# A change to a kernel

A Trainium2 kernel in Tile. Each change is traced through the code before it is run; then its result is given, and at the end why.

## The inputs

From the reference program:

~~~python
D_MODEL = 2048
BATCH = 1
SEQ = 256
DEPTH = 1
MLA_HEADS = 16
Q_LORA_RANK = 512
KV_LORA_RANK = 512
QK_NOPE_DIM = 128
QK_ROPE_DIM = 64
V_HEAD_DIM = 128
ROPE_THETA = 10000.0
Q_BLOCK = 128
SSD_EXPAND = 2
SSD_D_INNER = SSD_EXPAND * D_MODEL
SSD_HEAD_DIM = 64
SSD_HEADS = SSD_D_INNER // SSD_HEAD_DIM
SSD_GROUPS = 8
SSD_STATE = 128
SSD_CONV = 5
SSD_CHUNK = 128
SSD_CONV_DIM = SSD_D_INNER + 2 * SSD_GROUPS * SSD_STATE
FFN_DIM = 5632
FFN_CONV = 3
EPS = 1e-6
IN_WIDTHS = (Q_LORA_RANK, KV_LORA_RANK, QK_ROPE_DIM,
             SSD_D_INNER, SSD_CONV_DIM, SSD_HEADS, SSD_HEADS,
             D_MODEL, D_MODEL)
IN_DIM = sum(IN_WIDTHS)
IN_SPLITS = [int(v) for v in np.cumsum(IN_WIDTHS)[:-1]]
kernel_name = "bidir_hybrid_mla_ssd_convffn"
~~~

The reference program's inputs, by name, type and shape:

~~~text
x: float32 [1, 256, 2048]
positions: int32 [1, 256]
norm_mix_w: float32 [1, 2048]
w_in: float32 [1, 2048, 15552]
q_norm_w: float32 [1, 512]
w_uq: float32 [1, 512, 3072]
kv_norm_w: float32 [1, 512]
w_ukv: float32 [1, 512, 4096]
w_o_attn: float32 [1, 2048, 2048]
ssd_conv_w: float32 [1, 5, 6144]
ssd_conv_b: float32 [1, 6144]
a_log_fwd: float32 [1, 64]
a_log_bwd: float32 [1, 64]
dt_bias_fwd: float32 [1, 64]
dt_bias_bwd: float32 [1, 64]
ssd_d: float32 [1, 64]
ssd_norm_w: float32 [1, 4096]
w_o_ssd: float32 [1, 4096, 2048]
w_out: float32 [1, 2048, 2048]
norm_ffn_w: float32 [1, 2048]
ffn_w_up: float32 [1, 2048, 11264]
ffn_conv_w: float32 [1, 3, 11264]
ffn_conv_b: float32 [1, 11264]
ffn_w_down: float32 [1, 5632, 2048]
norm_final_w: float32 [2048]
~~~

## The kernel

This version passes the check below.

~~~python
import numpy as np
from contextlib import ExitStack
import concourse.bass as bass
import concourse.tile as tile
from concourse import mybir
from concourse._compat import with_exitstack
F32 = mybir.dt.float32
F32R = mybir.dt.float32r
I32 = mybir.dt.int32
AF = mybir.ActivationFunctionType
ALU = mybir.AluOpType
AX = mybir.AxisListType
P = 128
S = 256
D = 2048
KD = D // P
H_MLA = 16
G = 8
NFF = 44
EPS = 1e-6
QSCALE = (128 + 64) ** -0.5
_VEC = [("nmix", 16), ("qn", 4), ("kvn", 4), ("cw", 240), ("cb", 48), ("dtb", 1), ("alog", 1),
        ("dsk", 32), ("ssdn", 32), ("nffn", 16), ("fcw", 264), ("fcb", 88), ("nfin", 16)]
VOFF, _o = {}, 0
for _n, _k in _VEC:
    VOFF[_n] = _o
    _o += _k
NVEC = _o
C_ID, C_U, C_L, C_PERM, C_INVF, C_SGN = 0, 128, 256, 384, 512, 513
NCONST = 514
class Job:
    def __init__(self, src, nb, mm, evac):
        self.src, self.nb, self.mm, self.evac = src, nb, mm, evac
        self.sides, self.post = [], []
@with_exitstack
def tile_bidir_hybrid_layer(ctx: ExitStack, tc, xT, pos, vec, cst, w_in, w_r, w_v, w_qk, w_oa,
                            w_os, w_out, w_up, w_dn, out, RAWB=3, HB=5, NPG=28, NP1=24):
    nc = tc.nc
    cp = ctx.enter_context(tc.tile_pool(name="cp", bufs=1))
    wp = ctx.enter_context(tc.tile_pool(name="wp", bufs=1))
    pp = ctx.enter_context(tc.tile_pool(name="pp", bufs=1))
    gps = ctx.enter_context(tc.tile_pool(name="gps", bufs=4, space=bass.MemoryType.PSUM))
    sps = ctx.enter_context(tc.tile_pool(name="sps", bufs=4, space=bass.MemoryType.PSUM))
    dr = ctx.enter_context(tc.tile_pool(name="dr", bufs=1, space=bass.MemoryType.DRAM))
    act, dve, pe = nc.scalar, nc.vector, nc.tensor
    def page(shape, dt=F32, name="pg"):
        return pp.tile(shape, dt, tag="pg", bufs=NPG, name=name)
    def p1(shape=(P, S), dt=F32, name="p1"):
        return pp.tile(list(shape), dt, tag="p1", bufs=NP1, name=name)
    def gpsum(shape):
        return gps.tile(shape, F32, tag="g", name="g")
    def spsum(shape):
        return sps.tile(shape, F32, tag="s", name="s")
    def f32(ap):
        return ap.bitcast(F32)
    V = cp.tile([P, NVEC], F32, name="V")
    CT = cp.tile([P, NCONST], F32, name="CT")
    nc.scalar.dma_start(V[:, :16], vec[:, :16])
    xpg = []
    def load_x(q):
        t = page([P, 4, S], name=f"x{q}")
        nc.sync.dma_start(t, xT[:, 4 * q:4 * q + 4, :])
        xpg.append(t)
    ones = cp.tile([P, P], F32, name="ones")
    dve.memset(ones, 1.0)
    epsc = cp.tile([P, 1], F32, name="epsc")
    dve.memset(epsc, EPS)
    def vcol(name, i=0):
        o = VOFF[name] + i
        return V[:, o:o + 1]
    ident, U, L, PERM = (CT[:, o:o + P] for o in (C_ID, C_U, C_L, C_PERM))
    jobs = []
    raws = {}
    halves = []
    def load(i):
        if i >= len(jobs) or i in raws:
            return
        j = jobs[i]
        t = wp.tile([P, 16, P], F32, tag="raw", bufs=RAWB, name="raw")
        raws[i] = t
        if i == 0:
            for h in range(2):
                load_x(2 * h)
                nc.sync.dma_start(t[:, 8 * h:8 * h + 8, :], j.src[:, 8 * h:8 * h + 8, :])
                load_x(2 * h + 1)
        else:
            nc.sync.dma_start(t[:, :j.nb, :], j.src)
    hl = {}
    hptr = [0]
    def split_to(n):
        while hptr[0] < min(n, len(halves)):
            i, h, nb = halves[hptr[0]]
            r = raws[i][:, 8 * h:8 * h + nb, :]
            wh = wp.tile([P, 8, P], F32R, tag="wh", bufs=HB, name="wh")
            wl = wp.tile([P, 8, P], F32R, tag="wl", bufs=HB, name="wl")
            act.activation(wh[:, :nb, :], r, AF.Copy)
            dve.tensor_sub(wl[:, :nb, :], r, f32(wh[:, :nb, :]))
            hl[hptr[0]] = (wh, wl)
            hptr[0] += 1
    def mm3(ps, wH, wL, xH, xL, first, last):
        pe.matmul(ps, lhsT=wH, rhs=xH, start=first, stop=False)
        pe.matmul(ps, lhsT=wH, rhs=xL, start=False, stop=False)
        pe.matmul(ps, lhsT=wL, rhs=xH, start=False, stop=last)
    def dense(src, nb, get, evac, cell=None, k0=0, ktot=None):
        cell = {} if cell is None else cell
        ktot = nb if ktot is None else ktot
        def mm(h, n, wh, wl):
            if k0 == 0 and h == 0:
                cell["ps"] = gpsum([P, S])
            for b in range(n):
                k = k0 + 8 * h + b
                xh, xl = get(k)
                mm3(cell["ps"], wh[:, b, :], wl[:, b, :], xh, xl, k == 0, k == ktot - 1)
        def ev():
            if k0 + nb == ktot:
                evac(cell["ps"])
        j = Job(src, nb, mm, ev)
        jobs.append(j)
        return j
    def token_sums(accs):
        ss = spsum([P, 2])
        for c in range(2):
            for i, a in enumerate(accs):
                pe.matmul(ss[:, c:c + 1], lhsT=a[:, c * P:(c + 1) * P], rhs=ones[:, :1], start=i == 0,
                          stop=i == len(accs) - 1)
        return ss
    def rsqrt_tok(ss, n):
        r = cp.tile([P, 2], F32, tag="rt", bufs=3, name="rtok")
        act.activation(r, ss, AF.Sqrt, scale=1.0 / n, bias=epsc)
        dve.reciprocal(r, r)
        return r
    def spread(r):
        dg = p1((P, 2, P), name="dg")
        ps = spsum([P, S])
        for c in range(2):
            dve.tensor_scalar(dg[:, c, :], ident, r[:, c:c + 1], None, ALU.mult)
            pe.matmul(ps[:, c * P:(c + 1) * P], lhsT=ones, rhs=dg[:, c, :], start=True, stop=True)
        return ps
    def rsqrt_of(accs, n, name):
        ps = spread(rsqrt_tok(token_sums(accs), n))
        r = p1(name=name)
        act.activation(r, ps, AF.Copy)
        return r
    nHL, xHL, r_x = {}, {}, {}
    def emit_xw(q):
        hi, lo = page([P, 4, S], F32R, name="xH"), page([P, 4, S], F32R, name="xL")
        for k in range(4):
            x, w = xpg[q][:, k, :], vcol("nmix", 4 * q + k)
            act.activation(hi[:, k, :], x, AF.Identity, scale=w)
            dve.scalar_tensor_tensor(lo[:, k, :], x, w, f32(hi[:, k, :]), ALU.mult, ALU.subtract)
        xHL[q] = (hi, lo)
    def emit_xsq():
        acc = page([P, 4, S], name="xacc")
        act.activation(acc, xpg[0], AF.Square)
        for q in range(1, 4):
            sq = page([P, 4, S], name="xsq")
            act.activation(sq, xpg[q], AF.Square)
            dve.tensor_add(acc, acc, sq)
        dve.tensor_add(acc[:, 0:2, :], acc[:, 0:2, :], acc[:, 2:4, :])
        r_x["acc"] = acc
    def emit_xr():
        acc = r_x.pop("acc")
        r_x["t"] = rsqrt_tok(token_sums([acc[:, 0, :], acc[:, 1, :]]), D)
        ps = spread(r_x["t"])
        r_x["r"] = p1(name="r_x")
        act.activation(r_x["r"], ps, AF.Copy)
    def emit_n(q):
        hi, lo = page([P, 4, S], F32R, name="nH"), page([P, 4, S], F32R, name="nL")
        for k in range(4):
            x = xpg[q][:, k, :]
            dve.scalar_tensor_tensor(x, x, vcol("nmix", 4 * q + k), r_x["r"], ALU.mult, ALU.mult)
        act.activation(hi, xpg[q], AF.Copy)
        dve.tensor_sub(lo, xpg[q], f32(hi))
        nHL[q] = (hi, lo)
    def getx(k):
        hi, lo = xHL[k // 4]
        return hi[:, k % 4, :], lo[:, k % 4, :]
    def getn(k):
        hi, lo = nHL[k // 4]
        return hi[:, k % 4, :], lo[:, k % 4, :]
    rot = {}
    def emit_rope_tables():
        cosT = rot["c"] = p1(name="cosT")
        sinT = rot["s"] = p1(name="sinT")
        pi_ = p1(dt=I32, name="posi")
        nc.scalar.dma_start(pi_, pos.broadcast_to([P, S]))
        a = p1(name="ang")
        k = p1(name="angk")
        kh = p1(name="angkh")
        dve.tensor_copy(a, pi_)
        dve.tensor_scalar(a, a, CT[:, C_INVF:C_INVF + 1], None, ALU.mult)
        MAGIC = 12582912.0
        dve.tensor_scalar(k, a, float(np.float32(1.0 / (2 * np.pi))), MAGIC, ALU.mult, ALU.add)
        dve.tensor_scalar(k, k, MAGIC, None, ALU.subtract)
        dve.tensor_scalar(kh, k, 1.0 / 2048.0, MAGIC, ALU.mult, ALU.add)
        dve.tensor_scalar(kh, kh, MAGIC, 2048.0, ALU.subtract, ALU.mult)
        dve.tensor_sub(k, k, kh)
        rest = 2 * np.pi
        for bits in (9, 21, 33):
            c = float(np.floor(rest * 2.0 ** bits) / 2.0 ** bits)
            rest -= c
            for t in (kh, k):
                dve.scalar_tensor_tensor(a, t, -c, a, ALU.mult, ALU.add)
        lim = float(np.nextafter(np.float32(np.pi), np.float32(0)))
        dve.tensor_scalar(a, a, lim, -lim, ALU.min, ALU.max)
        act.activation(sinT, a, AF.Sin)
        act.activation(cosT, a, AF.Sin, scale=0.5)
        dve.tensor_mul(cosT, cosT, cosT)
        dve.tensor_scalar(cosT, cosT, -2.0, 1.0, ALU.mult, ALU.add)
        dve.tensor_scalar(sinT, sinT, CT[:, C_SGN:C_SGN + 1], None, ALU.mult)
    def rope(q, oH, oL):
        sw = spsum([P, S])
        pe.matmul(sw, lhsT=PERM, rhs=q, start=True, stop=True)
        t = p1(name="rt")
        dve.tensor_mul(t, sw, rot["s"])
        dve.tensor_mul(q, q, rot["c"])
        dve.tensor_add(t, t, q)
        act.activation(oH, t, AF.Copy)
        dve.tensor_sub(oL, t, f32(oH))
    lat = {}
    def lat_evac(which, m):
        def ev(ps):
            if m == 0:
                lat[which] = page([P, 4, S], name=which)
                lat[which + "s"] = p1(name=which + "s")
            sq = lat[which + "s"] if m == 0 else p1(name="sq1")
            act.activation(lat[which][:, m, :], ps, AF.Copy)
            act.activation(sq, ps, AF.Square)
            if m:
                dve.tensor_add(lat[which + "s"], lat[which + "s"], sq)
        return ev
    def lat_norm(which, wname):
        u = cp.tile([P, 2], F32, tag="rt", bufs=3, name="u")
        dve.tensor_mul(u, token_sums([lat[which + "s"]]), r_x["t"])
        dve.tensor_mul(u, u, r_x["t"])
        v = rsqrt_tok(u, 512)
        dve.tensor_mul(v, v, r_x["t"])
        ps = spread(v)
        r = p1(name="r_" + which)
        act.activation(r, ps, AF.Copy)
        t = lat[which]
        for k in range(4):
            dve.scalar_tensor_tensor(t[:, k, :], t[:, k, :], vcol(wname, k), r, ALU.mult, ALU.mult)
        hi, lo = page([P, 4, S], F32R, name="latH"), page([P, 4, S], F32R, name="latL")
        act.activation(hi, t, AF.Copy)
        dve.tensor_sub(lo, t, f32(hi))
        lat[which + "HL"] = (hi, lo)
    dts = {}
    dtok = p1((P, 2, P), name="dtok")
    acs = p1((P, 2, P), name="acs")
    wsuf = cp.tile([P, 2, 64], F32, name="wsuf")
    nea = cp.tile([P, 1], F32, name="nea")
    acsD = dr.tile([2, P, P], F32, name="acsD")
    def dt_evac(ps):
        v = p1(name="dtv")
        dve.tensor_scalar(v, ps, vcol("dtb"), None, ALU.add)
        dts["v"] = v
    def dt_softplus():
        v = dts["v"]
        act.activation(nea, vcol("alog"), AF.Exp)
        e, t, t2, o = p1(name="e"), p1(name="t"), p1(name="t2"), p1(name="o")
        act.activation(e, v, AF.Abs)
        act.activation(e, e, AF.Exp, scale=-1.0)
        dve.tensor_scalar(t, e, 2.0, None, ALU.add)
        dve.reciprocal(t, t)
        dve.tensor_mul(t, t, e)
        dve.tensor_mul(t2, t, t)
        n = 9
        dve.tensor_scalar(o, t2, 2.0 / (2 * n + 1), 2.0 / (2 * n - 1), ALU.mult, ALU.add)
        for k in range(n - 2, -1, -1):
            dve.tensor_mul(o, o, t2)
            dve.tensor_scalar(o, o, 2.0 / (2 * k + 1), None, ALU.add)
        dve.tensor_mul(o, o, t)
        dve.scalar_tensor_tensor(o, v, 0.0, o, ALU.max, ALU.add)
        dts["dt"] = o
        a = p1(name="a")
        dve.tensor_scalar(a, o, nea, -1.0, ALU.mult, ALU.mult)
        dts["a"] = a
    def dt_tokens():
        ps = spsum([P, 2, S])
        for i, nm in enumerate(("dt", "a")):
            for c in range(2):
                pe.transpose(ps[:, i, c * P:(c + 1) * P], dts[nm][:, c * P:(c + 1) * P], ident)
        at = p1((P, 2, P), name="atok")
        act.activation(dtok, ps[:, 0, :].rearrange("p (c h) -> p c h", c=2), AF.Copy)
        act.activation(at, ps[:, 1, :].rearrange("p (c h) -> p c h", c=2), AF.Copy)
        dts["at"] = at
    def dt_cumsum():
        at = dts["at"]
        ps = spsum([P, 2, P])
        tot = spsum([P, 2, 64])
        for c in range(2):
            pe.matmul(ps[:, c, :64], lhsT=U, rhs=at[:, c, :64], start=True, stop=True)
            pe.matmul(ps[:, c, 64:], lhsT=L, rhs=at[:, c, 64:], start=True, stop=True)
            pe.matmul(tot[:, c, :], lhsT=ones, rhs=at[:, c, 64 * c:64 * c + 64], start=True, stop=True)
        act.activation(acs, ps, AF.Copy)
        w = p1((P, 2, 64), name="w")
        for c in range(2):
            h = slice(64 * c, 64 * c + 64)
            dve.tensor_sub(w[:, c, :], tot[:, c, :], acs[:, c, h])
        act.activation(w, w, AF.Exp)
        for c in range(2):
            h = slice(64 * c, 64 * c + 64)
            dve.tensor_mul(wsuf[:, c, :], w[:, c, :], dtok[:, c, h])
    def dt_rows():
        ps = spsum([P, 2, P])
        for c in range(2):
            pe.transpose(ps[:, c, :], acs[:, c, :], ident)
        row = p1((P, 2, P), name="row")
        act.activation(row, ps, AF.Copy)
        for c in range(2):
            nc.sync.dma_start(acsD[c], row[:, c, :])
    qk, vv, rp, oT = {}, {}, {}, {}
    kr = {}
    def kr_evac(ps):
        t = p1(name="krf")
        act.activation(t, ps, AF.Copy)
        dts["krf"] = t
    def kr_rope():
        kr[0], kr[1] = p1(dt=F32R, name="krH"), p1(dt=F32R, name="krL")
        rope(dts["krf"], kr[0], kr[1])
    def r_job(i):
        hi, lo = lat["qHL"]
        cell = {}
        def mm(h, n, wh, wl):
            ps = gpsum([P, 2, S])
            cell[h] = ps
            for b in range(2):
                for k in range(4):
                    mm3(ps[:, b, :], wh[:, 4 * b + k, :], wl[:, 4 * b + k, :], hi[:, k, :], lo[:, k, :],
                        k == 0, k == 3)
            t = page([P, 2, S], name="rf")
            act.activation(t, ps, AF.Copy)
            cell["f", h] = t
        def ev():
            pass
        def ro():
            for h in range(2):
                t = page([P, 2, 2, S], F32R, name="rp")
                for b in range(2):
                    rope(cell["f", h][:, b, :], t[:, 0, b, :], t[:, 1, b, :])
                rp[2 * i + h] = t
        j = Job(w_r[i], 16, mm, ev)
        jobs.append(j)
        return j, ro
    def v_job(i):
        hi, lo = lat["kvHL"]
        cell = {}
        def mm(h, n, wh, wl):
            if h == 0:
                cell["ps"] = [gpsum([P, 512]), gpsum([P, 512])]
            wH = wh.rearrange("p (k b) m -> p k (b m)", k=2)
            wL = wl.rearrange("p (k b) m -> p k (b m)", k=2)
            for t in range(2):
                ts = slice(t * P, (t + 1) * P)
                for kk in range(2):
                    k = 2 * h + kk
                    ps = cell["ps"][t]
                    pe.matmul(ps, lhsT=hi[:, k, ts], rhs=wH[:, kk, :], start=k == 0, stop=False)
                    pe.matmul(ps, lhsT=hi[:, k, ts], rhs=wL[:, kk, :], start=False, stop=False)
                    pe.matmul(ps, lhsT=lo[:, k, ts], rhs=wH[:, kk, :], start=False, stop=k == 3)
        def ev():
            vh, vl = page([P, 2, 512], F32R, name="vh"), page([P, 2, 512], F32R, name="vl")
            for t in range(2):
                act.activation(vh[:, t, :], cell["ps"][t], AF.Copy)
                dve.tensor_sub(vl[:, t, :], cell["ps"][t], f32(vh[:, t, :]))
            vv[i] = (vh, vl)
        j = Job(w_v[i], 16, mm, ev)
        jobs.append(j)
        return j
    def qk_job(i):
        def mm(h, n, wh, wl):
            hi, lo = lat["qHL" if h == 0 else "kvHL"]
            ps = gpsum([P, 2, S])
            for b in range(2):
                for k in range(4):
                    mm3(ps[:, b, :], wh[:, 4 * b + k, :], wl[:, 4 * b + k, :], hi[:, k, :], lo[:, k, :],
                        k == 0, k == 3)
            t = page([P, 2, 2, S], F32R, name="qk")
            act.activation(t[:, 0], ps, AF.Copy)
            dve.tensor_sub(t[:, 1], ps, f32(t[:, 0]))
            qk[i, h] = t
        j = Job(w_qk[i], 16, mm, lambda: None)
        jobs.append(j)
        return j
    att = {}
    def att1(h):
        q, k = qk[h // 2, 0], qk[h // 2, 1]
        b = h % 2
        r = rp[h // 4]
        rb, ro = (h // 2) % 2, 64 * (h % 2)
        ps = spsum([P, 2, S])
        for c in range(2):
            cs = slice(c * P, (c + 1) * P)
            mm3(ps[:, c, :], q[:, 0, b, cs], q[:, 1, b, cs], k[:, 0, b, :], k[:, 1, b, :], True, False)
            mm3(ps[:, c, :], r[ro:ro + 64, 0, rb, cs], r[ro:ro + 64, 1, rb, cs],
                kr[0][ro:ro + 64, :], kr[1][ro:ro + 64, :], False, True)
        m = cp.tile([P, 6], F32, tag="sm", bufs=4, name="sm")
        dve.tensor_reduce(m[:, 0:2], ps, AX.X, ALU.max)
        dve.tensor_scalar(m[:, 0:2], m[:, 0:2], -QSCALE, None, ALU.mult)
        p = page([P, 2, S], name="p")
        for c in range(2):
            act.activation(p[:, c, :], ps[:, c, :], AF.Exp, bias=m[:, c:c + 1], scale=QSCALE,
                           accum_out=m[:, 2 + c:3 + c])
        dve.reciprocal(m[:, 4:6], m[:, 2:4])
        for c in range(2):
            dve.tensor_scalar(p[:, c, :], p[:, c, :], m[:, 4 + c:5 + c], None, ALU.mult)
        att[h] = p
    def att2(h):
        p = att.pop(h)
        ps = spsum([P, 2, S])
        for kb in range(2):
            for c in range(2):
                pe.transpose(ps[:, kb, c * P:(c + 1) * P], p[:, c, kb * P:(kb + 1) * P], ident)
        t = page([P, 2, 2, S], F32R, name="pT")
        act.activation(t[:, 0], ps, AF.Copy)
        dve.tensor_sub(t[:, 1], ps, f32(t[:, 0]))
        att[h, "T"] = t
    def att3(h):
        t = att.pop((h, "T"))
        vh, vl = vv[h // 4]
        d = slice((h % 4) * P, (h % 4) * P + P)
        ps = spsum([P, S])
        for kb in range(2):
            mm3(ps, vh[:, kb, d], vl[:, kb, d], t[:, 0, kb, :], t[:, 1, kb, :], kb == 0, kb == 1)
        if h % 2 == 0:
            oT[h // 2] = page([P, 2, 2, S], F32R, name="oT")
        o = oT[h // 2]
        act.activation(o[:, 0, h % 2, :], ps, AF.Copy)
        dve.tensor_sub(o[:, 1, h % 2, :], ps, f32(o[:, 0, h % 2, :]))
    def geto(k):
        return oT[k // 2][:, 0, k % 2, :], oT[k // 2][:, 1, k % 2, :]
    ta, ts_ = {}, {}
    def gate_evac(store, m):
        def ev(ps):
            if m % 4 == 0:
                store[m // 4] = page([P, 4, S], name="gate")
            act.activation(store[m // 4][:, m % 4, :], ps, AF.Tanh, scale=0.5)
        return ev
    mixD = dr.tile([4, P, 4, S], F32, name="mixD")
    def oa_evac(m):
        def ev(ps):
            t = ta[m // 4]
            dve.scalar_tensor_tensor(t[:, m % 4, :], t[:, m % 4, :], 1.0, ps, ALU.add, ALU.mult)
            if m % 4 == 3:
                nc.sync.dma_start(mixD[m // 4], t)
        return ev
    class Grp:
        pass
    grp = [Grp() for _ in range(G)]
    ypg = {}
    ssd_ss = {}
    def conv5(ps, cb, o):
        act.activation(o, ps, AF.Identity, scale=vcol("cw", 2 * 48 + cb), bias=vcol("cb", cb))
        for k, a, b in ((0, slice(2, S), slice(0, S - 2)), (1, slice(1, S), slice(0, S - 1)),
                        (3, slice(0, S - 1), slice(1, S)), (4, slice(0, S - 2), slice(2, S))):
            dve.scalar_tensor_tensor(o[:, a], ps[:, b], vcol("cw", k * 48 + cb), o[:, a], ALU.mult, ALU.add)
        act.activation(o, o, AF.Silu)
    def bc_evac(g, which):
        def ev(ps):
            o = p1(name="bcf")
            conv5(ps, (32 if which == "B" else 40) + g, o)
            hi, lo = p1(dt=F32R, name="bcH"), p1(dt=F32R, name="bcL")
            act.activation(hi, o, AF.Copy)
            dve.tensor_sub(lo, o, f32(hi))
            setattr(grp[g], which, (hi, lo))
        return ev
    def x_evac(g, j):
        def ev(ps):
            if j == 0:
                grp[g].x = page([P, 4, S], name="xs")
            conv5(ps, 4 * g + j, grp[g].x[:, j, :])
        return ev
    def z_evac(g, j):
        def ev(ps):
            if j == 0:
                grp[g].z = page([P, 4, S], name="sz")
            act.activation(grp[g].z[:, j, :], ps, AF.Silu)
        return ev
    def ssd_load(g):
        q = grp[g]
        q.F, q.B_ = {}, {}
        for c in range(2):
            for d, st in ((0, q.F), (1, q.B_)):
                st[c] = page([P, 8, P], name="FB")
                r0 = 64 * d + 8 * g
                nc.sync.dma_start(st[c], acsD[c:c + 1, r0:r0 + 8, :].broadcast_to([P, 8, P]))
    def ssd_decay(g, c):
        q = grp[g]
        F, B = q.F[c], q.B_[c]
        if c == 0:
            q.pr = page([P, 4, S], name="pr")
        for hh in range(2):
            hs = slice(64 * hh, 64 * hh + 64)
            act.activation(q.pr[hs, :, c * P:(c + 1) * P], (B if c == 0 else F)[hs, hh::2, :], AF.Exp)
        for h in range(8):
            i = 8 * g + h
            dve.tensor_scalar(F[:, h, :], F[:, h, :], acs[:, c, i:i + 1], None, ALU.subtract)
            dve.scalar_tensor_tensor(F[:, h, :], B[:, h, :], acs[:, c, 64 + i:65 + i], F[:, h, :],
                                     ALU.subtract, ALU.min)
        act.activation(F, F, AF.Exp)
    def ssd_cb(g):
        q = grp[g]
        ps = spsum([P, 2, S])
        for c in range(2):
            cs = slice(c * P, (c + 1) * P)
            mm3(ps[:, c, :], q.B[0][:, cs], q.B[1][:, cs], q.C[0], q.C[1], True, True)
        v = ps.rearrange("p c (d l) -> p (c d) l", d=2)
        q.cU, q.cL, q.cX = p1((P, 2, P), name="cU"), p1((P, 2, P), name="cL"), p1((P, 2, P), name="cX")
        diag = v[:, 0::3, :]
        dve.tensor_tensor(q.cU, diag, U.unsqueeze(1).broadcast_to([P, 2, P]), ALU.mult)
        dve.tensor_tensor(q.cL, diag, L.unsqueeze(1).broadcast_to([P, 2, P]), ALU.mult)
        act.activation(q.cX, v[:, 1:3, :], AF.Copy)
    def ssd_p(g, c):
        q = grp[g]
        B = q.B_[c]
        for h in range(8):
            i = 8 * g + h
            dve.tensor_scalar(B[:, h, :], q.cL[:, c, :], dtok[:, c, 64 + i:65 + i], None, ALU.mult)
            dve.scalar_tensor_tensor(B[:, h, :], q.cU[:, c, :], dtok[:, c, i:i + 1], B[:, h, :],
                                     ALU.mult, ALU.add)
    def ssd_g(g, c):
        q = grp[g]
        dve.tensor_mul(q.F[c], q.F[c], q.B_[c])
    def ssd_xt(g):
        q = grp[g]
        q.xt = page([P, 2, 512], name="xt")
        q.xw = page([P, 2, 512], name="xw")
        for c in range(2):
            ps = spsum([P, 512])
            for j in range(4):
                pe.transpose(ps[:, j * P:(j + 1) * P], q.x[:, j, c * P:(c + 1) * P], ident)
            act.activation(q.xt[:, c, :], ps, AF.Copy)
            dve.tensor_tensor(q.xw[:, c, :].rearrange("p (h d) -> p h d", h=8),
                              ps.rearrange("p (h d) -> p h d", h=8),
                              wsuf[:, c, 8 * g:8 * g + 8].unsqueeze(2).broadcast_to([P, 8, 64]), ALU.mult)
    def ssd_y(g, j0):
        q = grp[g]
        if j0 == 0:
            ypg[g] = page([P, 4, S], name="y")
        px, ps = spsum([P, 2, S]), spsum([P, 2, S])
        for b in range(2):
            j = j0 + b
            js = slice(j * P, (j + 1) * P)
            for c in range(2):
                pe.matmul(px[:, b, c * P:(c + 1) * P], lhsT=q.xw[:, 1 - c, js], rhs=q.cX[:, 1 - c, :],
                          start=True, stop=True)
            for c in range(2):
                for hh in range(2):
                    h = 2 * j + hh
                    pe.matmul(ps[64 * hh:64 * hh + 64, b, c * P:(c + 1) * P],
                              lhsT=q.xt[:, c, h * 64:h * 64 + 64], rhs=q.F[c][:, h, :], start=True, stop=True)
        t = page([P, 2, S], name="yx")
        dve.tensor_mul(t, px, q.pr[:, j0:j0 + 2, :])
        y = ypg[g][:, j0:j0 + 2, :]
        for b in range(2):
            dve.scalar_tensor_tensor(y[:, b, :], q.x[:, j0 + b, :], vcol("dsk", 4 * g + j0 + b), ps[:, b, :],
                                     ALU.mult, ALU.add)
        dve.tensor_add(y, y, t)
    def ssd_fin(g, j0):
        y = ypg[g][:, j0:j0 + 2, :]
        dve.tensor_mul(y, y, grp[g].z[:, j0:j0 + 2, :])
        if g == 0 and j0 == 0:
            ssd_ss["a"] = page([P, 2, S], name="ssacc")
            act.activation(ssd_ss["a"], y, AF.Square)
        else:
            sq = page([P, 2, S], name="sq")
            act.activation(sq, y, AF.Square)
            dve.tensor_add(ssd_ss["a"], ssd_ss["a"], sq)
    yHL = {}
    r_ssd = {}
    def ssd_r():
        r_ssd["r"] = rsqrt_of([ssd_ss["a"][:, b, :] for b in range(2)], 4096, "r_ssd")
    def ssd_split(g):
        for b in range(2):
            t = page([P, 2, 2, S], F32R, name="yHL")
            for j in range(2):
                k = 2 * b + j
                w = vcol("ssdn", 4 * g + k)
                act.activation(t[:, 0, j, :], ypg[g][:, k, :], AF.Identity, scale=w)
                dve.scalar_tensor_tensor(t[:, 1, j, :], ypg[g][:, k, :], w, f32(t[:, 0, j, :]),
                                         ALU.mult, ALU.subtract)
            yHL[2 * g + b] = t
    def gety(k):
        return yHL[k // 2][:, 0, k % 2, :], yHL[k // 2][:, 1, k % 2, :]
    mixS, mHL = {}, {}
    def mix_load(q):
        mixS[q] = page([P, 4, S], name="mixS")
        nc.sync.dma_start(mixS[q], mixD[q])
    def os_evac(m):
        def ev(ps):
            t = ts_[m // 4][:, m % 4, :]
            o = p1(name="ms")
            dve.tensor_mul(o, ps, r_ssd["r"])
            dve.scalar_tensor_tensor(o, t, 1.0, o, ALU.add, ALU.mult)
            dve.tensor_add(o, o, mixS[m // 4][:, m % 4, :])
            if m % 2 == 0:
                mHL[m // 2] = page([P, 2, 2, S], F32R, name="mHL")
            hi, lo = mHL[m // 2][:, 0, m % 2, :], mHL[m // 2][:, 1, m % 2, :]
            act.activation(hi, o, AF.Copy)
            dve.tensor_sub(lo, o, f32(hi))
        return ev
    def getm(k):
        return mHL[k // 2][:, 0, k % 2, :], mHL[k // 2][:, 1, k % 2, :]
    hp, hHL = {}, {}
    ssh = p1(name="ssh")
    def x_load(q):
        hp[q] = page([P, 4, S], name="h")
        nc.sync.dma_start(hp[q], xT[:, 4 * q:4 * q + 4, :])
    def sumsq(acc, v, first):
        if first:
            act.activation(acc, v, AF.Square)
        else:
            sq = p1(name="sqh")
            act.activation(sq, v, AF.Square)
            dve.tensor_add(acc, acc, sq)
    def wo_evac(m):
        def ev(ps):
            h = hp[m // 4][:, m % 4, :]
            dve.scalar_tensor_tensor(h, ps, 0.5, h, ALU.mult, ALU.add)
            if m % 2 == 0:
                hHL[m // 2] = page([P, 2, 2, S], F32R, name="hHL")
            hi, lo = hHL[m // 2][:, 0, m % 2, :], hHL[m // 2][:, 1, m % 2, :]
            w = vcol("nffn", m)
            act.activation(hi, h, AF.Identity, scale=w)
            dve.scalar_tensor_tensor(lo, h, w, f32(hi), ALU.mult, ALU.subtract)
            sumsq(ssh, h, m == 0)
        return ev
    def geth(k):
        return hHL[k // 2][:, 0, k % 2, :], hHL[k // 2][:, 1, k % 2, :]
    r_ffn = {}
    def ffn_r():
        r_ffn["r"] = rsqrt_of([ssh], D, "r_ffn")
    gv, aHL = {}, {}
    def conv3(ps, cb):
        u, o = p1(name="u"), p1(name="uc")
        dve.tensor_mul(u, ps, r_ffn["r"])
        act.activation(o, u, AF.Identity, scale=vcol("fcw", 88 + cb), bias=vcol("fcb", cb))
        for k, a, b in ((0, slice(1, S), slice(0, S - 1)), (2, slice(0, S - 1), slice(1, S))):
            dve.scalar_tensor_tensor(o[:, a], u[:, b], vcol("fcw", k * 88 + cb), o[:, a], ALU.mult, ALU.add)
        return o
    def gate_ev(m):
        def ev(ps):
            o = conv3(ps, m)
            act.activation(o, o, AF.Silu)
            gv[m] = o
        return ev
    def val_ev(m):
        def ev(ps):
            o = conv3(ps, NFF + m)
            dve.tensor_mul(o, o, gv.pop(m))
            if m % 2 == 0:
                aHL[m // 2] = page([P, 2, 2, S], F32R, name="aHL")
            hi, lo = aHL[m // 2][:, 0, m % 2, :], aHL[m // 2][:, 1, m % 2, :]
            act.activation(hi, o, AF.Copy)
            dve.tensor_sub(lo, o, f32(hi))
        return ev
    ssf = p1(name="ssf")
    fin = {}
    def dn_evac(m, last):
        def ev(ps):
            h = hp[m // 4][:, m % 4, :]
            dve.tensor_add(h, h, ps)
            if last:
                if m < 15:
                    sumsq(ssf, h, m == 0)
                else:
                    fin["sq"] = p1(name="sqf")
                    act.activation(fin["sq"], h, AF.Square)
                act.activation(h, h, AF.Identity, scale=vcol("nfin", m))
        return ev
    def final():
        r = spread(rsqrt_tok(token_sums([ssf, fin["sq"]]), D))
        rb = r.unsqueeze(1)
        for q in range(4):
            for k in range(0, 4, 2):
                h = hp[q][:, k:k + 2, :]
                dve.tensor_tensor(h, rb.broadcast_to([P, 2, S]), h, ALU.mult)
                if q == 3 or k:
                    a = k if q == 3 else 0
                    nc.sync.dma_start(out[:, 4 * q + a:4 * q + k + 2, :], hp[q][:, a:k + 2, :])
    win_i = [0]
    def win(evac, get=getn):
        j = dense(w_in[win_i[0]], 16, get, evac)
        win_i[0] += 1
        return j
    late = []
    def at(slot, fn, *a):
        late.append((slot, lambda: fn(*a)))
    for m in range(4):
        win(lat_evac("q", m), getx)
    for m in range(4):
        win(lat_evac("kv", m), getx)
    win(kr_evac)
    win(dt_evac)
    at(1, emit_xsq)
    at(2, emit_xr)
    at(3, emit_rope_tables)
    for q in range(4):
        at(4 + q, emit_n, q)
    at(6, lat_norm, "q", "qn")
    at(10, lat_norm, "kv", "kvn")
    at(10, kr_rope)
    at(24, dt_softplus)
    at(26, dt_tokens)
    at(28, dt_cumsum)
    at(30, dt_rows)
    ga = [0]
    def ga_job():
        win(gate_evac(ta, ga[0]))
        ga[0] += 1
    def defer(maker, src, i):
        cell = {}
        def mm(*a):
            if "j" not in cell:
                n = len(jobs)
                r = maker(i)
                cell["j"] = r
                del jobs[n:]
            j = cell["j"][0] if isinstance(cell["j"], tuple) else cell["j"]
            j.mm(*a)
        def ev():
            j = cell["j"][0] if isinstance(cell["j"], tuple) else cell["j"]
            j.evac()
        jobs.append(Job(src[i], 16, mm, ev))
        return cell
    def R(i):
        s = len(jobs)
        c = defer(r_job, w_r, i)
        at(s + 2, lambda: c["j"][1]())
    def Vj(i):
        defer(v_job, w_v, i)
    def QK(i):
        s = len(jobs)
        defer(qk_job, w_qk, i)
        for b in range(2):
            at(s + 2 + b, att1, 2 * i + b)
            at(s + 3 + b, att2, 2 * i + b)
            at(s + 4 + b, att3, 2 * i + b)
    for it in "g g R0 V0 QK0 g QK1 V1 QK2 g QK3 V2 R1 g QK4 g QK5 V3 QK6 g QK7 g g g g".split():
        if it == "g":
            ga_job()
        elif it[0] == "R":
            R(int(it[1]))
        elif it[0] == "V":
            Vj(int(it[1]))
        else:
            QK(int(it[2]))
    for m in range(16):
        dense(w_oa[m], 16, geto, oa_evac(m))
        if ga[0] < 16:
            ga_job()
    for g in range(G):
        b = len(jobs)
        win(bc_evac(g, "B"))
        win(bc_evac(g, "C"))
        for j in range(4):
            win(x_evac(g, j))
        for j in range(4):
            win(z_evac(g, j))
        at(b - 3, ssd_load, g)
        at(b + 0, ssd_decay, g, 0)
        at(b + 3, ssd_decay, g, 1)
        at(b + 4, ssd_cb, g)
        at(b + 5, ssd_p, g, 0)
        at(b + 6, ssd_g, g, 0)
        at(b + 7, ssd_p, g, 1)
        at(b + 8, ssd_g, g, 1)
        at(b + 8, ssd_xt, g)
        at(b + 10, ssd_y, g, 0)
        at(b + 11, ssd_y, g, 2)
        at(b + 12, ssd_fin, g, 0)
        at(b + 13, ssd_fin, g, 2)
    b = len(jobs)
    for m in range(16):
        win(gate_evac(ts_, m))
    for g in range(G):
        at(b + 5 + g + (1 if g > 5 else 0), ssd_split, g)
    at(b + 6, ssd_r)
    b = len(jobs)
    for m in range(16):
        cell = {}
        dense(w_os[m, 0], 16, gety, os_evac(m), cell, 0, 32)
        dense(w_os[m, 1], 16, gety, os_evac(m), cell, 16, 32)
    for q in range(4):
        at(b + 8 * q - (1 if q else 0), mix_load, q)
    b = len(jobs)
    for m in range(16):
        dense(w_out[m], 16, getm, wo_evac(m))
    for q in range(4):
        at(b + max(4 * q - 2, 0), x_load, q)
    b = len(jobs)
    parts = ((0, 16), (16, 32), (32, 44))
    di = 0
    for pi, (m0, m1) in enumerate(parts):
        for m in range(m0, m1):
            dense(w_up[2 * m], 16, geth, gate_ev(m))
            dense(w_up[2 * m + 1], 16, geth, val_ev(m))
        n = m1 - m0
        for m in range(16):
            dense(w_dn[m][:, m0 * P:m1 * P].rearrange("p (k m) -> p k m", m=P), n,
                  lambda k, m0=m0: (aHL[(m0 + k) // 2][:, 0, k % 2, :], aHL[(m0 + k) // 2][:, 1, k % 2, :]),
                  dn_evac(m, pi == 2))
    jobs[b].post.append(ffn_r)
    assert win_i[0] == w_in.shape[0], (win_i[0], w_in.shape)
    for s, fn in late:
        jobs[s].sides.append(fn)
    base = []
    for i, j in enumerate(jobs):
        base.append(len(halves))
        for h in range((j.nb + 7) // 8):
            halves.append((i, h, min(8, j.nb - 8 * h)))
    load(0)
    nc.sync.dma_start(V[:, 16:], vec[:, 16:])
    nc.sync.dma_start(CT, cst)
    for i in range(1, RAWB):
        load(i)
    warm = spsum([P, P])
    for i in range(13):
        pe.matmul(warm, lhsT=ones, rhs=ones, start=True, stop=True)
    split_to(1)
    for q in range(4):
        emit_xw(q)
        if q == 1:
            split_to(2)
    for i, j in enumerate(jobs):
        load(i + RAWB - 1)
        for fn in j.sides:
            fn()
        for h in range((j.nb + 7) // 8):
            n = base[i] + h
            k = halves[min(n + HB - 1, len(halves) - 1)][0]
            for q in range(i, k + 1):
                load(q)
            split_to(n + HB)
            wh, wl = hl.pop(n)
            j.mm(h, halves[n][2], wh, wl)
        raws.pop(i, None)
        for fn in j.post:
            fn()
        j.evac()
    final()
def _blocks(w, cols):
    w = w[:, cols]
    k, n = w.shape
    return w.reshape(k // P, P, n // P, P).transpose(2, 1, 0, 3)
def _layout(inp):
    a = {}
    x = inp["x"].reshape(S, KD, P)
    a["xT"] = x.transpose(2, 1, 0)
    a["pos"] = inp["positions"].reshape(1, S)
    def cols(v, n):
        return v.reshape(n, P).transpose(1, 0)
    rep = np.repeat(inp["ssd_d"][0], 64)
    a["vec"] = np.concatenate([
        cols(inp["norm_mix_w"][0], 16), cols(inp["q_norm_w"][0], 4), cols(inp["kv_norm_w"][0], 4),
        cols(inp["ssd_conv_w"][0].reshape(-1), 240), cols(inp["ssd_conv_b"][0], 48),
        np.concatenate([inp["dt_bias_fwd"][0], inp["dt_bias_bwd"][0]])[:, None],
        np.concatenate([inp["a_log_fwd"][0], inp["a_log_bwd"][0]])[:, None],
        cols(rep, 32), cols(inp["ssd_norm_w"][0], 32), cols(inp["norm_ffn_w"][0], 16),
        cols(inp["ffn_conv_w"][0].reshape(-1), 264), cols(inp["ffn_conv_b"][0], 88),
        cols(inp["norm_final_w"], 16)], axis=1)
    i = np.arange(P)
    invf = (10000.0 ** (-(i % 32) / 32.0)).astype(np.float32)
    sgn = np.where((i % 64) < 32, -1.0, 1.0).astype(np.float32)
    eye = np.eye(P, dtype=np.float32)
    up = np.triu(np.ones((P, P), np.float32))
    a["cst"] = np.concatenate([eye, up, up.transpose(1, 0), eye[i ^ 32], invf[:, None], sgn[:, None]], axis=1)
    o = np.cumsum([0, 512, 512, 64, 4096, 6144, 64, 64, 2048, 2048])
    r = np.arange
    seq = [r(0, 1024), r(o[2], o[3]), r(o[2], o[3]), r(o[5], o[7])]
    seq.append(r(o[7], o[8]))
    xb = o[4]
    for g in range(G):
        seq += [xb + 4096 + g * P + r(P), xb + 5120 + g * P + r(P), xb + 512 * g + r(512),
                o[3] + 512 * g + r(512)]
    seq.append(r(o[8], o[9]))
    a["w_in"] = _blocks(inp["w_in"][0], np.concatenate(seq))
    uq = inp["w_uq"][0].reshape(4, P, 16, 192)
    ukv = inp["w_ukv"][0].reshape(4, P, 16, 256)
    a["w_r"] = uq[:, :, :, 128:].reshape(4, P, 2, 4, 128).transpose(2, 1, 3, 0, 4).reshape(2, P, 16, P)
    a["w_v"] = ukv[:, :, :, 128:].reshape(4, P, 4, 512).transpose(2, 1, 0, 3).reshape(4, P, 16, P)
    qn = uq[:, :, :, :128].reshape(4, P, 8, 2, 128)
    kn = ukv[:, :, :, :128].reshape(4, P, 8, 2, 128)
    a["w_qk"] = np.concatenate([qn, kn], axis=3).transpose(2, 1, 3, 0, 4).reshape(8, P, 16, P)
    every = r(D)
    a["w_oa"] = _blocks(inp["w_o_attn"][0], every)
    a["w_os"] = _blocks(inp["w_o_ssd"][0], every).reshape(16, P, 2, 16, P).transpose(0, 2, 1, 3, 4)
    a["w_out"] = _blocks(inp["w_out"][0], every)
    up_ = np.stack([r(5632).reshape(NFF, P), 5632 + r(5632).reshape(NFF, P)], axis=1).reshape(-1)
    a["w_up"] = _blocks(inp["ffn_w_up"][0], up_)
    a["w_dn"] = _blocks(inp["ffn_w_down"][0], every).reshape(16, P, NFF * P)
    return a
_NAMES = ["xT", "pos", "vec", "cst", "w_in", "w_r", "w_v", "w_qk", "w_oa", "w_os", "w_out", "w_up", "w_dn"]
def kernel(**inputs):
    import concourse.bacc as _bacc
    from concourse.bass_utils import run_bass_kernel_spmd as _run
    lay = _layout({k: np.asarray(v) for k, v in inputs.items()})
    nc = _bacc.Bacc("TRN2", target_bir_lowering=False, num_devices=1)
    arrays, args = {}, []
    for name in _NAMES:
        a = np.ascontiguousarray(lay[name])
        arrays[f"in_{name}"] = a
        args.append(nc.dram_tensor(f"in_{name}", a.shape, mybir.dt.from_np(a.dtype), kind="ExternalInput").ap())
    args.append(nc.dram_tensor("out_0", (P, KD, S), F32, kind="ExternalOutput").ap())
    with tile.TileContext(nc) as tc:
        tile_bidir_hybrid_layer(tc, *args)
    r = _run(nc, [arrays], core_ids=[0])
    return np.ascontiguousarray(r.results[0]["out_0"].transpose(2, 1, 0)).reshape(1, S, D)
~~~

## The check

Each version is built for the chip and then run in the instruction-level simulator with its race detector on. The run must end, and the outputs must be finite and agree with the reference within bounds. A version can fail by a data race, a semaphore race, a deadlock, NaN or inf, wrong values, a read of memory that it has not written, or a refusal by the build. The simulator fills memory that was never written with NaN and refuses most reads of bytes that still belong to an earlier tile. Tile gives a tile its slot at its first write; tiles of one tag take their slots in the order in which the code first writes them, while other ready work may be reordered; a deadlock over slots is found when the kernel is built.

## Change 1, to the kernel above

~~~diff
--- before.py
+++ after.py
@@ -118,15 +118,16 @@
         jobs.append(j)
         return j
     def token_sums(accs):
-        ss = spsum([P, 2])
-        for c in range(2):
-            for i, a in enumerate(accs):
-                pe.matmul(ss[:, c:c + 1], lhsT=a[:, c * P:(c + 1) * P], rhs=ones[:, :1], start=i == 0,
+        ss = [spsum([P, 1]), spsum([P, 1])]
+        for i, a in enumerate(accs):
+            for c in range(2):
+                pe.matmul(ss[c], lhsT=a[:, c * P:(c + 1) * P], rhs=ones[:, :1], start=i == 0,
                           stop=i == len(accs) - 1)
         return ss
     def rsqrt_tok(ss, n):
         r = cp.tile([P, 2], F32, tag="rt", bufs=3, name="rtok")
-        act.activation(r, ss, AF.Sqrt, scale=1.0 / n, bias=epsc)
+        for c in range(2):
+            act.activation(r[:, c:c + 1], ss[c], AF.Sqrt, scale=1.0 / n, bias=epsc)
         dve.reciprocal(r, r)
         return r
     def spread(r):
@@ -231,9 +232,11 @@
         return ev
     def lat_norm(which, wname):
         u = cp.tile([P, 2], F32, tag="rt", bufs=3, name="u")
-        dve.tensor_mul(u, token_sums([lat[which + "s"]]), r_x["t"])
+        ss = token_sums([lat[which + "s"]])
+        for c in range(2):
+            dve.tensor_mul(u[:, c:c + 1], ss[c], r_x["t"][:, c:c + 1])
         dve.tensor_mul(u, u, r_x["t"])
-        v = rsqrt_tok(u, 512)
+        v = rsqrt_tok([u[:, c:c + 1] for c in range(2)], 512)
         dve.tensor_mul(v, v, r_x["t"])
         ps = spread(v)
         r = p1(name="r_" + which)
@@ -493,9 +496,9 @@
         for hh in range(2):
             hs = slice(64 * hh, 64 * hh + 64)
             act.activation(q.pr[hs, :, c * P:(c + 1) * P], (B if c == 0 else F)[hs, hh::2, :], AF.Exp)
+        dve.tensor_tensor(F, F, acs[:, c, 8 * g:8 * g + 8].unsqueeze(2).broadcast_to([P, 8, P]), ALU.subtract)
         for h in range(8):
             i = 8 * g + h
-            dve.tensor_scalar(F[:, h, :], F[:, h, :], acs[:, c, i:i + 1], None, ALU.subtract)
             dve.scalar_tensor_tensor(F[:, h, :], B[:, h, :], acs[:, c, 64 + i:65 + i], F[:, h, :],
                                      ALU.subtract, ALU.min)
         act.activation(F, F, AF.Exp)
@@ -516,7 +519,7 @@
         B = q.B_[c]
         for h in range(8):
             i = 8 * g + h
-            dve.tensor_scalar(B[:, h, :], q.cL[:, c, :], dtok[:, c, 64 + i:65 + i], None, ALU.mult)
+            act.activation(B[:, h, :], q.cL[:, c, :], AF.Copy, scale=dtok[:, c, 64 + i:65 + i])
             dve.scalar_tensor_tensor(B[:, h, :], q.cU[:, c, :], dtok[:, c, i:i + 1], B[:, h, :],
                                      ALU.mult, ALU.add)
     def ssd_g(g, c):
@@ -657,6 +660,7 @@
         return ev
     ssf = p1(name="ssf")
     fin = {}
+    fin_t = cp.tile([P, 1], F32, name="fin_t")
     def dn_evac(m, last):
         def ev(ps):
             h = hp[m // 4][:, m % 4, :]
@@ -667,6 +671,8 @@
                 else:
                     fin["sq"] = p1(name="sqf")
                     act.activation(fin["sq"], h, AF.Square)
+                if m == 2:
+                    act.activation(fin_t, epsc, AF.Sqrt)
                 act.activation(h, h, AF.Identity, scale=vcol("nfin", m))
         return ev
     def final():
@@ -694,13 +700,13 @@
     win(kr_evac)
     win(dt_evac)
     at(1, emit_xsq)
-    at(2, emit_xr)
-    at(3, emit_rope_tables)
+    at(3, emit_xr)
     for q in range(4):
         at(4 + q, emit_n, q)
-    at(6, lat_norm, "q", "qn")
+    at(8, lat_norm, "q", "qn")
     at(10, lat_norm, "kv", "kvn")
-    at(10, kr_rope)
+    at(9, emit_rope_tables)
+    at(12, kr_rope)
     at(24, dt_softplus)
     at(26, dt_tokens)
     at(28, dt_cumsum)
@@ -737,7 +743,7 @@
             at(s + 2 + b, att1, 2 * i + b)
             at(s + 3 + b, att2, 2 * i + b)
             at(s + 4 + b, att3, 2 * i + b)
-    for it in "g g R0 V0 QK0 g QK1 V1 QK2 g QK3 V2 R1 g QK4 g QK5 V3 QK6 g QK7 g g g g".split():
+    for it in "g g g R0 V0 QK0 g QK1 V1 QK2 g QK3 V2 R1 g QK4 g QK5 V3 QK6 g QK7 g g g g g".split():
         if it == "g":
             ga_job()
         elif it[0] == "R":
~~~

### Trace

1. The diff, hunk by hunk.
- `token_sums`: one `[P, 2]` PSUM tile becomes two `[P, 1]` tiles of tag "s" (4 slots). The loops swap, with `i` outside and `c` inside.
- `rsqrt_tok`: one Sqrt over `[P, 2]` becomes two, over `r[:, c:c+1]`.
- `lat_norm`: the product is taken per column, and a list of `u` slices goes to `rsqrt_tok`.
- `ssd_decay`: eight per-head subtractions become one `tensor_tensor` with a broadcast `acs` slice.
- `ssd_p`: the first multiply moves from VectorE to an ACT Copy with `scale=dtok[...]`.
- `fin_t`: a new `[P, 1]` tile in `cp`, written once by a Sqrt.
- Slots: `emit_xr` 2→3, `lat_norm q` 6→8, rope tables 3→9, `kr_rope` 10→12.
- Job string: one more "g" before R0 and one more at the end.

2. `token_sums`. In `emit_xr` there are two accs, so the order is ss0 start, ss1 start, ss0 stop, ss1 stop. Does the second start wipe the first sum's bits? The Trainium skill's PSUM page says a starting matmul clears the bits of the whole 2 KiB bank in the quadrants it writes, so two open groups in one bank would break. Here each group is its own `spsum` tile, and Tile pads PSUM tiles to one bank. Hence ss0 and ss1 lie in different banks, and the interleaving is harmless. The old single tile would not have allowed this loop order; the two tiles do.

3. Slots of tag "s". At most ss0, ss1 and then the `spread` tile are held, 3 of 4. The ss tiles are released after the two Sqrts (or the two `tensor_mul`s), neither of which needs another PSUM slot.

4. All callers. `rsqrt_of`, `emit_xr` and `final` pass the list straight to `rsqrt_tok`, which indexes `ss[c]`. `lat_norm` passes two SBUF slices of `u`. No caller still treats the result as one tile. `r` and `u` have both columns written before `dve.reciprocal(r, r)` and `dve.tensor_mul(u, u, r_x["t"])` read them. Tag "rt" begins with the same sequence as before: `r_x["t"]`, u, v, u, v in 3 slots. The second u takes a slot left by the first u or v.

5. `ssd_decay`. For g=0, c=0, `acs[:, 0, 0:8]` gives column h to `F[:, h, :]`, the old `acs[:, c, i:i+1]` with i = h. For g=7 the slice is 56:64, still the forward half. The broadcast operand has the form that `ssd_xt` gives `wsuf`. Both inputs are in SBUF and start at partition 0, so the quadrant hang condition is not met. Output and in0 are element-for-element the same bytes. For c = 1 the Exp into `q.pr` reads F before the subtraction in program order, and Tile orders that write after the read.

6. `ssd_p`. Is a pointer scale legal on ACT? The skill's ScalarE page gives scale as an immediate or a per-partition pointer operand; `dtok[:, c, 64+i:65+i]` is `[P, 1]` fp32 in SBUF. With no bias the result is cL·dtok, as before. Copy's operands get special handling that is not detailed; the emitter for Copy is not printed, but scaling is part of the stated function. The following `scalar_tensor_tensor` reads `B[:, h, :]` from another engine, and Tile supplies that wait. ssd_decay's reads of `B` precede it in the list (slots b and b+3 against b+5 and b+7).

7. `fin_t`. It reads `epsc`, set at the start, and nobody reads it. Space in bytes: pages 28·4096 = 114688, p1 24·1024 = 24576, raw 24576, wh and wl 40960, together 204800. In `cp`: V 3072, CT 2080, ones 512, wsuf 512, and the small tiles 32 (epsc) + 32 (nea) + 96 (rt) + 128 (sm) + 32 (fin_t). The sum is 211296, against about 212,800 (about 208 KiB). It fits.

8. Moved slots. `emit_xsq` at 1 sets acc, and `emit_xr` at 3 pops it. `emit_n` at 4 to 7 needs `r_x["r"]`: present. Job 8 is the first `getn` job, after `emit_n(3)`. `lat_norm q` at 8 follows job 3's evac, and kv at 10 follows job 7's. Rope tables at 9 precede `kr_rope` at 12, whose `krf` comes from job 8. R0 is now job 13: it needs `qHL` (8), and its rope at 15 needs the tables (9). The first `att1` is at 17, after `kr` is made. Every read has its writer earlier.

9. Job count. "g" goes from 11 to 13, and the oa loop then adds 3 instead of 5. Either way 16 gates and 56 jobs stand before the SSD groups, so `w_in` indices and `b` agree. Gates 14 to 16 follow oa0 to oa2, and `ta[3]` is created at g13, before oa12.

10. Pages: does the shifted gate overrun 28? `ta[1]` is now created at g5, job 20, before QK3 and R1 rather than after R1. Early peak, at job 7: nHL 8, xHL 8, xpg 4, lat 2 = 22. At R1 (job 23): nHL 8, q and kv splits 4, ta 2, vv1 and vv2 4, rp1 1, qk3 2, oT 3, pT5, p6 = 26, plus two `rf` = 28. `rp[0]` went after `att1(3)` and vv0 after `att3(3)`. QK3 itself peaks at 27. So R1 fits exactly.

11. Slot 24 follows that peak. `att3(5)` writes into the existing oT2 and frees pT5. `att2(6)` reads p6 by transposes before pT6's first write. `att1(7)`'s matmuls release qk3 and rp1 before p7 is written. Slots therefore come free.

12. QK5 to QK6 counts higher: with p10 and QK6's pages, 31 in plain program order. Is that a deadlock? Matmuls of `att3(9)`, transposes of `att2(10)` and matmuls of `att1(11)` need only PSUM; they release pT9, p10 and qk5 and can be taken ahead. The string "QK4 g QK5 V3 QK6" and the two `ta` pages there are unaltered, so this stretch gains no pressure.

13. After QK7: at job 32 nHL 8, ta 3 (with `ta[2]`), vv3 2, oT 6, rp3 1, qk7 2, pT12 and p13 = 24. At job 36: 8 + 4 + 8 = 20. p1 holds at most near a dozen of 24 through attention.

14. Weighing. No fault was found. The riskiest new access is the interleaved pair of accumulations, closed by `ss = [spsum([P, 1]), spsum([P, 1])]` giving two banks. Next are the exact fit of 28 pages at R1 and the ACT Copy with a pointer scale. The forecast is that the version builds, runs and agrees with the reference.

Verdict before the run: it passes the check (chance of passing: 89 in 100).

### Result

The version passed the check.

## Why change 1 passed

A near version read memory that it had not written, or went out of bounds:

~~~text
RuntimeError: Attempt to read data for sbuf tensor oT_3186 (id: 368) accessed memory that's potentially conflicting with
  - p_2913 (line 47, id: 344)
~~~

From that version to this one:

~~~diff
--- before.py
+++ after.py
@@ -744,5 +744,5 @@
             at(s + 3 + b, att2, 2 * i + b)
             at(s + 4 + b, att3, 2 * i + b)
-    for it in "g g g R0 V0 QK0 g QK1 V1 QK2 g QK3 V2 R1 g QK4 g QK5 V3 QK6 g QK7 g g g".split():
+    for it in "g g g R0 V0 QK0 g QK1 V1 QK2 g QK3 V2 R1 g QK4 g QK5 V3 QK6 g QK7 g g g g g".split():
         if it == "g":
             ga_job()
~~~

The place that could most easily break is the start of the `w_oa` jobs. `QK` hangs its last `att3` on `at(s + 4 + b, att3, 2 * i + b)`. With three leading "g", QK7 is job 31, so `att3` of head 14 runs in slot 35 and head 15 in slot 36. `oT[7]` gets its second half, the one `geto(15)` returns, only from head 15.

In this version five "g" follow QK7 (jobs 32 to 36), so the first `dense(w_oa[m], 16, geto, oa_evac(m))` is job 37, after slot 36.

The near version has three trailing "g", so that job is 35. Its sides emit head 14, then its second half reads k = 15 before head 15 is emitted. No write precedes that read in program order, so Tile has nothing to wait for. The message names `oT_3186` against `p_2913`: both are pages of tag "pg", and the unwritten half likely still belongs to the `p` tile.

The earlier kernel had QK7 at 30, head 15 in slot 35 and the first such job at 35; sides run before `j.mm`, which protected it. The rule comes from the code's slot order and the message: a read must be emitted after its writer.

On a chip. No chip run of this version is shown, and a pass in the simulator leaves that open.

The trace in hindsight. One count is false, without harm to the forecast: step 10 puts four `xpg` pages at job 7, but `emit_n` of 0, 1 and 2 in slots 4 to 6 made the last reads of three of them, so the early peak is 19 in program order, not 22. The other recounts hold: 211296 bytes, 56 jobs, 28 pages at R1, 31 at QK6 in program order. Steps 2 to 4 settle the PSUM accumulation, and the pass settles that the build accepts step 10's exact fit and step 12's reordering.

The gap is in steps 8 and 9. "Every read has its writer earlier" is true, but the readers listed stop at the first `att1`; `geto`'s read of `oT[7]` is not set against `att3` of head 15, which is what the trailing "g" jobs protect. Step 9 counts the gates without that deadline. Step 13's "near a dozen" for p1 is an uncounted guess, and step 12's "can be taken ahead" rested on scheduler freedom.

To carry over. When jobs are inserted into a schedule whose side work sits at fixed offsets from a job index, compute the slot of the last producer and the index of the first consumer of each tile, down to the half written last.
